# A change to a kernel

A Trainium2 kernel in raw Bass. Each change is traced through the code before it is run; then its result is given, and at the end why.

## The inputs

From the reference program:

~~~python
D_MODEL = 1024
BATCH = 1
SEQ = 256
DEPTH = 1
GRID_W = 64
CTX_LEN = 256
NA_HEADS = 8
NA_HEAD_DIM = 64
NA_WIDTH = NA_HEADS * NA_HEAD_DIM
NA_KH = 8
NA_KW = 16
DN_HEADS = 8
DN_DK = 64
DN_DV = 64
DN_QK_W = DN_HEADS * DN_DK
DN_WIDTH = DN_HEADS * DN_DV
DN_CONV_W = 2 * DN_QK_W + DN_WIDTH
DN_CHUNK = 64
CONV_K = 3
ROPE_BASE = 10000.0
EPS = 1e-6
PROJ_WIDTH = 4 * NA_WIDTH + DN_CONV_W + DN_WIDTH + 4 * DN_HEADS + 2 * D_MODEL
DEPTH_2 = 2
CHUNK = 64
SGU_GROUPS = 4
SGU_GROUP_DIM = 64
SGU_WIDTH = SGU_GROUPS * SGU_GROUP_DIM
SGU_BLOCK = 128
RET_HEADS = 4
RET_KDIM = 64
RET_VDIM = 64
POOL_WINDOWS = (2, 4, 8, 16)
POOL_GROUP_DIM = 64
POOL_WIDTH = 4 * POOL_GROUP_DIM
MLA_HEADS = 4
MLA_Q_RANK = 256
MLA_KV_RANK = 128
MLA_NOPE_DIM = 64
MLA_ROPE_DIM = 32
MLA_V_DIM = 64
Q_BLOCK = 128
N_BRANCH = 4
BRANCH_WIDTH = 256
D_FF = 2816
PLE_DIM = 256
ALPHA = (2 * DEPTH_2) ** 0.25
BETA = (8 * DEPTH_2) ** -0.25
LN_EPS = 1e-5
RMS_EPS = 1e-6
GN_EPS = 1e-5
IN_COLS = sum(IN_SIZES)
def setup_inputs(seed=0):
    out = dict(first_inputs(seed))
    for name, value in second_inputs(seed + 1).items():
        if name != "x":
            out[name + "_2"] = value
    return out
def setup_inputs(seed=0):
    import zlib
    import numpy as np
    out = dict(_drawn_inputs(seed))
    spreads = {}
    factors = {'ctx': 4.095,
     'mod_b': 8.0,
     'norm_w': 8.0,
     'na_q_norm': 8.0,
     'na_k_norm': 8.0,
     'na_rpb': 8.0,
     'dn_A_log': 2.939,
     'dn_norm_w': 8.0,
     'sgu_ln_g_2': 8.0,
     'sgu_ln_b_2': 8.0,
     'sgu_b_2': 3.332,
     'pool_scale_2': 5.162,
     'mla_q_norm_2': 8.0,
     'mla_kv_norm_2': 8.0}
    for name, (base, spread) in spreads.items():
        noise = np.random.default_rng([zlib.crc32(name.encode()), seed]).standard_normal(out[name].shape)
        drawn = base * np.exp(spread * noise) if base else spread * noise
        out[name] = jnp.asarray(drawn.astype(out[name].dtype))
    for name, factor in factors.items():
        out[name] = (out[name] * factor).astype(out[name].dtype)
    return out
~~~

## The kernel

This version passes the check below. Parts that the changes do not touch are left out, as marked.

~~~python
import concourse.bass as bass
from concourse import mybir
from contextlib import ExitStack
import numpy as np
P = 128
T = 256
D = 1024
KD = D // P
LAYERS = 2
FF = 2816
FK = FF // P
FB = FF // 256
H1, HD = 8, 64
RING = 4
SLOT = 4 * 512
ALPHA = (2 * LAYERS) ** 0.25
NEG = -1e30
CONST = {}
# ... lines 19 to 51 left out
BIAS_SLOTS = (MOD_SLOTS + 24 + 1, MOD_SLOTS + 24 + 2)
# ... lines 53 to 61 left out
def build(nc, stream, const, const_2, par1, par2, ln_params, rpb_bands, x_in, ctx_in, positions, out):
# ... lines 63 to 67 left out
    AX = mybir.AxisListType.X
    ctx = ExitStack()
    with ctx:
# ... lines 71 to 73 left out
        def S(name):
            if name not in sems:
                sems[name] = ctx.enter_context(nc.semaphore(name))
            return sems[name]
# ... lines 78 to 85 left out
        def carve(at, *dims):
            n = int(np.prod(dims))
            v = arena[:, at:at + n]
            if len(dims) == 1:
                return v
            if len(dims) == 2:
                return v.rearrange("p (a b) -> p a b", b=dims[1])
            return v.rearrange("p (a b c) -> p a b c", b=dims[1], c=dims[2])
# ... lines 94 to 101 left out
        def tiny(*dims):
            n = int(np.prod(dims))
            v = small[:, small_at[0]:small_at[0] + n]
            small_at[0] += n
            assert small_at[0] <= 1376
            if len(dims) == 2:
                v = v.rearrange("p (a b) -> p a b", b=dims[1])
            if len(dims) == 3:
                v = v.rearrange("p (a b c) -> p a b c", b=dims[1], c=dims[2])
            return v
        def K(name, a=0, b=None):
            at, width = CONST[name] if name in CONST else CONST_2[name]
            return cst[:, at + a:at + (width if b is None else b)]
        def P1(name, a=0, b=None):
            at, width = PAR1[name]
# ... lines 117 to 131 left out
        Z = 24576
        hT = carve(Z, KD, 512)
# ... lines 134 to 174 left out
        bias = [ring[:, s % RING * SLOT:(s % RING + 1) * SLOT].rearrange("p (h k) -> p h k", k=256) for s in BIAS_SLOTS]
# ... lines 176 to 210 left out
        xT_hi = rounded("xT_hi", 2048, KD, T)
        xT_lo = rounded("xT_lo", 29888, KD, T)
        hfT_hi = rounded("hfT_hi", 4096, FK, T)
        hfT_lo = rounded("hfT_lo", 17600, FK, T)
# ... lines 215 to 223 stand in the diff
        pr2 = carve(13824, PAR2_COLS)
        pT_hi = rounded("pT_hi", 40448, 2, T)
        pT_lo = rounded("pT_lo", 13824 + PAR2["pT"][0], 2, T)
        gates = carve(17600, 2, 4096)
        yb = carve(31936, 2, D)
        prj = carve(36032, 2, 2208)
        yT_hi = rounded("yT_hi", 36032, KD, T)
        yT_lo = rounded("yT_lo", 38080, KD, T)
        V = 4096
# ... lines 233 to 236 left out
        def parts(j):
            s = SPLIT_SLOTS[j] % RING
            hi = w_hi_first[first_buffer[j]] if j < SPLIT_1 else w_hi[layer_buffer(j)]
            return hi, ring_lo[:, s * SLOT:(s + 1) * SLOT]
        def last_user(j):
            if j >= SPLIT_1:
                users = [i for i in range(max(SPLIT_1, j - 20), j) if layer_buffer(i) == layer_buffer(j)]
                return users[-1] if users else None
            users = [i for i in range(j) if first_buffer[i] == first_buffer[j]]
# ... lines 246 to 259 stand in the diff
        gtmp = carve(V + 4608, 256)
        dtmp = ona[:, 0, :]
        cs2 = tiny(2, 2, 48)
# ... lines 263 to 269 left out
        cr = tiny(2, 2)
        st6 = tiny(2, 12)
        mv2 = tiny(2, 2)
# ... lines 273 to 279 stand in the diff
            v = x.rearrange("p h (g x s) -> p h g x s", x=2, s=2 ** lev)
            return v[:, :, :, d, :]
        groups = {}
# ... lines 283 to 286 left out
        def take(eng, name):
            b, use = groups[name]
            eng.wait_ge(full[b], use + 1)
            return bank(b), empty[b]
        def moved(eng, name):
            b, use = groups[name]
            eng.wait_ge(empty[b], use + 1)
        def summed(eng, name):
            b, use = groups[name]
            eng.wait_ge(full[b], use + 1)
# ... lines 297 to 307 left out
        def _(pe):
# ... lines 309 to 317 left out
            def open_bank(name):
                n = len(groups)
                b, use = n % 8, n // 8
                groups[name] = (b, use)
                if use:
                    pe.wait_ge(empty[b], use)
                return bank(b), full[b]
            def owe(ins, sem=None):
# ... lines 326 to 330 left out
            def mm(o, lhsT, rhs, first=True, last=True, sem=None):
                owe(nc.tensor.matmul(o, lhsT, rhs, start=first, stop=last), sem)
            def tr(o, i, sem=None):
                owe(nc.tensor.transpose(o, i, ident), sem)
# ... lines 335 to 354 left out
            def gemm(name, lhs, tiles, nk, width=512, source=None, pairs=None):
                w, done = source or chunks(nk, width)
                outs = [open_bank((name, t)) for t in tiles]
                for k in range(nk):
                    if pairs and k % 2 == 0:
                        moved(pe, (pairs, k // 2))
                    for t, (o, sem) in zip(tiles, outs):
                        mm(o[:, 0:width], lhs[:, k, t * P:(t + 1) * P], w(k), k == 0, k == nk - 1,
                           sem if k == nk - 1 else None)
                if source is None:
                    done((name, tiles[-1]))
            def split_chunks(width=512, hold=None):
                per = SLOT // width if width == 512 else KD
                held = []
                def chunk(k):
                    if len(held) <= k // per:
                        if held and (hold is None or len(held) < hold):
                            release(SPLIT_SLOTS[held[-1]])
                        held.append(state["split"])
                        assert SPLIT_SLOTS[state["split"]] == state["slot"]
                        state["slot"] += 1
                        state["split"] += 1
                        held_half[0] = 0
                    j = held[k // per]
                    at = slice(k % per * width, (k % per + 1) * width)
                    if held_half[0] <= (at.stop - 1) // (SLOT // 2):
                        held_half[0] = (at.stop - 1) // (SLOT // 2) + 1
                        sem, before = lo_sem(j)
                        pe.wait_ge(sem, before + held_half[0])
                    hi, lo = parts(j)
                    return hi[:, at], lo[:, at]
                held_half = [0]
# ... lines 387 to 396 stand in the diff
                        wh, wl = w(base + k)
                        at = slice(t * P, (t + 1) * P)
                        o = o[:, 0:width]
                        mm(o, hi[:, k, at], wh, k == 0, False)
                        mm(o, hi[:, k, at], wl, False, False)
                        mm(o, lo[:, k, at], wh, False, k == nk - 1, sem if k == nk - 1 else None)
                if source is None:
                    done((name, tiles[-1]))
            def split_products(o, sem, hi, lo, t, k, wh, wl, first, last):
# ... lines 406 to 408 left out
                mm(o, lo[:, k, at], wh, False, last, sem if last else None)
            def tile_gemm(name, hi, lo, features=None, between=None):
                w, done = split_chunks(hold=1)
                outs = [open_bank((name, t)) for t in range(2)]
                for t, (o, sem) in enumerate(outs):
                    for k in range(KD):
# ... lines 415 to 418 left out
                        split_products(o, sem, hi, lo, t, k, *w(k), k == 0, k == KD - 1)
# ... lines 420 to 423 left out
            def normed_features(k):
                o, sem = open_bank(("xnT", k))
                for t in range(4):
                    tr(o[:, t * P:(t + 1) * P], xn[:, t, k * P:(k + 1) * P], sem if t == 3 else None)
# ... lines 428 to 459 left out
            for blk in range(3):
                pair = [split_slot(), split_slot()]
                for j in range(4):
                    c = blk * 4 + j
                    o, sem = open_bank(("dn", c))
                    for part in (("high", "low", "rest") if c == 0 else ("both", "low")):
                        for k in range(KD):
# ... lines 467 to 470 left out
                            hi, lo = parts(s)
                            last = k == KD - 1 and part == ("rest" if c == 0 else "low")
# ... lines 473 to 495 left out
            hi, lo = parts(s)
# ... lines 497 to 686 left out
            def to_features(name, src, ready, count=None, quarters=range(4)):
                for q in quarters:
                    pe.wait_ge(S(ready), count or 2 * (q // 2) + 2)
                    o, sem = open_bank((name, q))
                    for j in range(2):
                        for t in range(2):
                            k = 2 * q + j
                            tr(o[:, (2 * j + t) * P:(2 * j + t + 1) * P], src(t, k), sem if j and t else None)
            def branch(br, cb, between=None):
# ... lines 696 to 746 left out
            def tile_features(name, ready, t):
                for b in range(2):
                    pe.wait_ge(S(ready), t + 1)
                    o, sem = open_bank((name, t, b))
                    for i in range(4):
                        k = 4 * b + i
                        tr(o[:, i * P:(i + 1) * P], xtok[:, t, k * P:(k + 1) * P], sem if i == 3 else None)
            def ffn(L, f):
                def hidden(cb):
                    for t in range(2):
                        moved(pe, ((f"up{L}{f}", cb), t))
                    o, sem = open_bank((f"hT{L}{f}", cb))
                    for j in range(2):
                        for t in range(2):
                            tr(o[:, (2 * j + t) * P:(2 * j + t + 1) * P], hh[:, cb % 2, t, j * P:(j + 1) * P],
                               sem if j and t else None)
                for cb in range(FB):
                    if f == 1 and cb == 0 and L:
                        tile_gemm((f"up{L}{f}", cb), xT_hi, xT_lo, f"xT{L}0", lambda: tile_features(f"xT{L}0", f"x{L}0", 1))
                    else:
                        split_gemm((f"up{L}{f}", cb), xT_hi, xT_lo, [0, 1], KD,
# ... lines 768 to 778 stand in the diff
                    for t, (o, sem) in enumerate(outs):
                        split_products(o, sem, hfT_hi, hfT_lo, t, k, *w(FK + k), k == 0, False)
                for t, (o, sem) in enumerate(outs):
                    for k in range(tail, FK):
                        split_products(o, sem, hfT_hi, hfT_lo, t, k, *w(FK + k), False, k == FK - 1)
# ... lines 784 to 786 left out
            for L in range(LAYERS):
# ... lines 788 to 806 left out
                for t in range(2):
                    pe.wait_ge(S(f"rqk{L}"), t + 1)
                    o, sem = open_bank((f"rT{L}", t))
                    for j in range(4):
                        tr(o[:, j * P:(j + 1) * P], prj[:, t, 512 + j * P:512 + (j + 1) * P], sem if j == 3 else None)
# ... lines 812 to 824 left out
                for t in range(2):
                    pe.wait_ge(S(f"cn{L}"), t + 1)
                    o, sem = open_bank((f"cT{L}", t))
                    for j in range(3):
                        tr(o[:, j * P:(j + 1) * P], prj[:, t, 1792 + j * P:1792 + (j + 1) * P], sem if j == 2 else None)
# ... lines 830 to 849 left out
                for t in range(2):
                    o, sem = open_bank((f"py{L}", t))
# ... lines 852 to 856 left out
                for t in range(2):
                    o, sem = open_bank((f"ry{L}", t))
                    for h in range(4):
                        v0, v1 = (prj[:, s, 1024 + h * 64:1024 + (h + 1) * 64] for s in range(2))
                        oh = o[:, h * 64:(h + 1) * 64]
                        mm(oh, RP[:, h, t * P:(t + 1) * P], v0, True, t == 0, sem if t == 0 and h == 3 else None)
# ... lines 863 to 920 stand in the diff
                split_gemm((f"pp{L}", 0), pT_hi, pT_lo, [0, 1], 2, 512, source)
                tile_features(f"xT{L}2", f"x{L}2", 0)
                split_gemm((f"pp{L}", 1), pT_hi, pT_lo, [0, 1], 2, 512, source, 2)
                source[1](((f"pp{L}", 1), 1))
                tile_gemm((f"pg{L}", 0), xT_hi, xT_lo, f"xT{L}2", lambda: tile_features(f"xT{L}2", f"x{L}2", 1))
# ... lines 926 to 931 left out
        def _(sp):
# ... lines 933 to 957 left out
        def _(pool):
# ... lines 959 to 1042 left out
        def _(act):
            chain = [0]
            def note(ins):
                chain[0] += 1
                ins.then_inc(S("act_chain"), 1)
            def link(ins):
                note(ins)
                act.wait_ge(S("act_chain"), chain[0])
            A = nc.scalar.activation
            def copy(o, i):
                return A(o, i, ACT.Copy)
            def by128(ps):
                return ps.rearrange("p (a b) -> p a b", b=P)
            def evacuate(name, o, view=None):
                ps, free = take(act, name)
                copy(o, ps if view is None else view(ps)).then_inc(free, 1)
# ... lines 1059 to 1062 left out
            for t in range(4):
                src = xtok[:, t, :] if t < 2 else ctxtok[:, t - 2, :]
# ... lines 1065 to 1071 left out
            def head(upto):
                while headed[0] < upto:
                    j = headed[0]
                    slot = SPLIT_SLOTS[j]
                    loaded(act, slot)
                    if last_user(j) is not None:
                        freed(act, SPLIT_SLOTS[last_user(j)])
                    if j == 8:
                        act.wait_ge(S("conv_act"), 12)
                    if j == 9:
                        summed(act, ("dnt", 11))
                    for i in range(2):
                        at = (slot % RING) * SLOT + i * SLOT // 2
                        copy(parts(j)[0][:, i * SLOT // 2:(i + 1) * SLOT // 2], ring[:, at:at + SLOT // 2])\
                            .then_inc(S("w_hi_done"), 1)
                    headed[0] += 1
# ... lines 1088 to 1225 left out
            by256 = lambda ps: ps.rearrange("p (a b) -> p a b", b=T)
# ... lines 1227 to 1232 left out
            def ffn(L, f, j, after):
                for cb in range(FB + 1):
                    if cb < FB:
                        head(j + 2 * cb + 4)
                        for t in range(2):
                            if cb >= 2:
                                moved(act, ((f"up{L}{f}", cb - 2), t))
                            ps, _ = take(act, ((f"up{L}{f}", cb), t))
                            A(hs[:, cb % 2, t, :], ps[:, 0:256], ACT.Silu).then_inc(S(f"silu{L}{f}"), 1)
                    if cb:
                        ps, _ = take(act, (f"hT{L}{f}", cb - 1))
                        copy(hfT_hi[:, 2 * cb - 2:2 * cb, :], by256(ps)).then_inc(S(f"hT_hi{L}{f}"), 1)
                head(after)
            def features_hi(L, which, t):
                for b in range(2):
                    ps, _ = take(act, (f"xT{L}{which}", t, b))
                    copy(xT_hi[:, 4 * b:4 * b + 4, t * P:(t + 1) * P], by128(ps)).then_inc(S(f"xT_hi{L}{which}"), 1)
            def norm_root(L, which, t):
                root(f"var{L}{which}", t + 1, rst[:, t, 0:1], mv2[:, t, 1:2], eps_ln)
            for L in range(LAYERS):
# ... lines 1253 to 1255 left out
                if L == 0:
                    head(j1 + 2)
                    for q in range(4):
                        ps, _ = take(act, ("xT00", q))
                        copy(xT_hi[:, 2 * q:2 * q + 2, :], by256(ps)).then_inc(S("xT_hi00"), 1)
# ... lines 1261 to 1270 left out
                for t in range(2):
                    ps, free = take(act, ((f"in{L}", 0), t))
                    A(prj[:, t, 0:512], ps, ACT.Gelu_apprx_tanh).then_inc(free, 1)
# ... lines 1274 to 1277 left out
                for t in range(2):
                    ps, free = take(act, ((f"in{L}", 2), t))
                    copy(prj[:, t, 1024:1280], ps[:, 0:256])
                    A(prj[:, t, 1280:1536], ps[:, 256:512], ACT.Silu).then_inc(free, 1)
# ... lines 1282 to 1289 left out
                for t in range(2):
                    moved(act, ((f"in{L}", 4), t))
                    act.wait_ge(S(f"rqk{L}"), 2)
                    link(A(rot[:, 0, 0:256], prj[:, t, 1792:2048], ACT.Square, accum_out=cr[:, t, 0:1]))
                    link(A(rot[:, 0, 256:384], prj[:, t, 2048:2176], ACT.Square, accum_out=cr[:, t, 1:2]))
                    link(A(css2[:, t, 0:1], cr[:, t, 0:1], ACT.Sqrt, bias=eps6, scale=1.0 / 256))
# ... lines 1296 to 1302 stand in the diff
                gate(0)
                gate(1)
                for t in range(2):
                    evacuate((f"rT{L}", t), rT[:, :, t * P:(t + 1) * P], by128)
                for q in range(2):
                    ps, free = take(act, (f"pl{L}", q))
                    copy(plT[0:64, 2 * q:2 * q + 2, :], by256(ps)[0:64]).then_inc(free, 1)
# ... lines 1310 to 1313 left out
                for t in range(2):
                    ps, free = take(act, (f"mq{L}", t))
                    A(mla_q[:, t, :], ps[:, 0:384], ACT.Copy, scale=96 ** -0.5).then_inc(free, 1)
                    ps, free = take(act, (f"mkv{L}", t))
# ... lines 1318 to 1357 stand in the diff
                norm_root(L, 2, 1)
                for cb in range(2):
                    for t in range(2):
                        evacuate(((f"pp{L}", cb), t), ple[:, t, cb * 512:(cb + 1) * 512])
                head(at + 36)
                features_hi(L, 2, 1)
                for cb in range(2):
                    head(at + 38 + 2 * cb)
                    for t in range(2):
                        ps, free = take(act, ((f"pg{L}", cb), t))
                        A(ple_gate[:, t, cb * 512:(cb + 1) * 512], ps, ACT.Sigmoid).then_inc(free, 1)
                ahead = 2 * (L + 1 < LAYERS)
# ... lines 1370 to 1378 left out
        def _(dve):
            chain = [0]
            def note(ins):
                chain[0] += 1
                ins.then_inc(S("dve_chain"), 1)
            def link(ins):
                note(ins)
                dve.wait_ge(S("dve_chain"), chain[0])
            V_ = nc.vector
            def mul(o, a, b):
                return V_.tensor_tensor(o, a, b, ALU.mult)
            def add(o, a, b):
                return V_.tensor_tensor(o, a, b, ALU.add)
            def sub(o, a, b):
                return V_.tensor_tensor(o, a, b, ALU.subtract)
# ... lines 1394 to 1419 left out
            for t in range(4):
                src = xtok[:, t, :] if t < 2 else ctxtok[:, t - 2, :]
                V_.tensor_scalar(xn[:, t, :], src, rs1[:, t:t + 1], None, ALU.mult).then_inc(S("xn"), 1)
            parted = [0]
            def part(upto):
                while parted[0] < upto:
                    j = parted[0]
                    at = SPLIT_SLOTS[j] % RING * SLOT
                    hi, lo = parts(j)
                    for i in range(2):
                        h = slice(i * SLOT // 2, (i + 1) * SLOT // 2)
                        dve.wait_ge(S("w_hi_done"), 2 * j + i + 1)
                        sub(lo[:, h], ring[:, at + h.start:at + h.stop], hi[:, h].bitcast(f32))\
                            .then_inc(S("w_lo_done"), 1)
                    parted[0] += 1
            def gate_row(i):
# ... lines 1436 to 1438 left out
                for j in range(4):
                    k = i % 2 * 4 + j
                    w = gate_w[i][:, j, :] if i < 3 or j < 2 else gate_w[4][:, j - 2, :]
                    if k:
                        ins = V_.scalar_tensor_tensor(acc, w, silu_c[:, k, 0:1], acc, ALU.mult, ALU.add)
                    else:
                        ins = V_.tensor_scalar(acc, w, silu_c[:, k, 0:1], None, ALU.mult)
# ... lines 1446 to 1458 left out
            for k in range(6):
                ps, free = take(dve, ("xnT", k))
                for i in range(2):
                    ins = V_.tensor_scalar(hT[:, k, i * T:(i + 1) * T], ps[:, i * T:(i + 1) * T],
# ... lines 1463 to 1688 left out
            def gated(br, cb, t):
                ps, free = take(dve, (f"u{br}{cb}", t))
                gt = gates1[:, t, br * 1024 + cb * 512:br * 1024 + (cb + 1) * 512]
# ... lines 1692 to 1757 left out
            by256 = lambda ps: ps.rearrange("p (a b) -> p a b", b=T)
            def features_lo(L, which, t):
                for b in range(2):
                    ps, free = take(dve, (f"xT{L}{which}", t, b))
                    dve.wait_ge(S(f"xT_hi{L}{which}"), 2 * t + b + 1)
                    at = slice(4 * b, 4 * b + 4), slice(t * P, (t + 1) * P)
                    sub(xT_lo[(slice(None),) + at], ps.rearrange("p (a b) -> p a b", b=P),
                        xT_hi[(slice(None),) + at].bitcast(f32)).then_inc(free, 1)
            def residual(L, which, name, t, cb, scale):
                ps, free = take(dve, ((name, cb), t))
                xs = xtok[:, t, cb * 512:(cb + 1) * 512]
                V_.scalar_tensor_tensor(xs, ps, scale / ALPHA, xs, ALU.mult, ALU.add).then_inc(free, 1)
# ... lines 1770 to 1774 left out
            def layer_norm(L, which, t):
                nxt = f"x{L}{which}" if which < 3 else f"x{L + 1}0"
# ... lines 1777 to 1784 left out
                V_.scalar_tensor_tensor(xs, xs, rst[:, t, 0:1], lnp[:, 1, :], ALU.mult, ALU.add).then_inc(S(nxt), 1)
                dve.wait_ge(S(nxt), t + 1)
# ... lines 1787 to 1792 stand in the diff
                layer_norm(L, which, 1)
                if nxt:
                    part(ahead)
                    features_lo(*nxt, 1)
            def ffn(L, f, j, after):
                def hidden_lo(cb):
                    ps, free = take(dve, (f"hT{L}{f}", cb))
                    dve.wait_ge(S(f"hT_hi{L}{f}"), cb + 1)
                    hi = hfT_hi[:, 2 * cb:2 * cb + 2, :]
                    sub(hfT_lo[:, 2 * cb:2 * cb + 2, :], by256(ps), hi.bitcast(f32)).then_inc(free, 1)
# ... lines 1803 to 1811 left out
                        hidden_lo(cb - 1)
                hidden_lo(FB - 1)
# ... lines 1814 to 1821 stand in the diff
                j1 = SPLIT_1 + L * SPLIT_L
                at = j1 + SPLIT_FFN
                j2 = at + 38
                if L == 0:
                    part(j1 + 1)
                    for q in range(4):
                        ps, free = take(dve, ("xT00", q))
                        dve.wait_ge(S("xT_hi00"), q + 1)
                        pair = slice(2 * q, 2 * q + 2)
                        sub(xT_lo[:, pair, :], by256(ps), xT_hi[:, pair, :].bitcast(f32)).then_inc(free, 1)
# ... lines 1832 to 1835 left out
                sub(pT_lo, par("pT").rearrange("p (k t) -> p k t", t=T), pT_hi.bitcast(f32)).then_inc(S(f"pT_lo{L}"), 1)
# ... lines 1837 to 1868 left out
                for t in range(2):
# ... lines 1870 to 1873 left out
                    V_.scalar_tensor_tensor(prj[:, t, 2048:2176], prj[:, t, 2048:2176], css2[:, t, 1:2],
                                            par("kv_norm"), ALU.mult, ALU.mult).then_inc(S(f"cn{L}"), 1)
# ... lines 1876 to 1886 left out
                for t in range(2):
                    ps, free = take(dve, (f"sgu{L}", t))
# ... lines 1889 to 1895 stand in the diff
                    ps, free = take(dve, (f"rs{L}", h))
                    mul(RP[:, h, :], ps[:, 0:384], K("ret_mask", h * 384, (h + 1) * 384)).then_inc(free, 1)
# ... lines 1898 to 1912 left out
                for t in range(2):
                    ps, free = take(dve, (f"py{L}", t))
                    mul(yb[:, t, 512:768], ps[:, 0:256], par("pool_scale")).then_inc(free, 1)
                for t in range(2):
# ... lines 1917 to 1921 left out
                    link(V_.tensor_reduce(g4[:, t, 4:8], heads(y), AX, ALU.add))
                    link(V_.tensor_scalar(g4[:, t, 4:8], g4[:, t, 4:8], 1.0 / 64, None, ALU.mult))
                    link(sub(heads(y), heads(y), wide(g4[:, t, 4:8], 64)))
# ... lines 1925 to 1985 stand in the diff
                part(at + 35)
                norm_tiles(L, 2, f"wo{L}", 1.0, (L, 2), at + 36)
# ... lines 1988 to 1999 left out
        def _(sp):
# ... lines 2001 to 2020 left out
def column_blocks(w, width=512):
    return [w[k:k + P, c:c + width] for c in range(0, w.shape[1], width) for k in range(0, w.shape[0], P)]
# ... lines 2023 to 2064 left out
    for name, (at, width) in CONST.items():
        blob[:, at:at + width] = c[name]
    blob_2 = np.zeros((P, CONST_COLS - CONST_COMMON), f)
    for name, (at, width) in CONST_2.items():
# ... lines 2069 to 2072 left out
    for name, (at, width) in layout.items():
# ... lines 2074 to 2077 left out
def layout(x):
# ... lines 2079 to 2083 left out
    pieces = [column_blocks(mod[:, :2 * D]), column_blocks(dn), np.concatenate([b, a], axis=1),
              column_blocks(naq), column_blocks(nak), column_blocks(nav), column_blocks(naz), column_blocks(dnz),
              column_blocks(gna), column_blocks(gdn), column_blocks(x["w_o_dn"][0]), column_blocks(x["w_o_na"][0]),
              column_blocks(x["w_out"][0][:512]), column_blocks(x["w_out"][0][512:])]
# ... lines 2088 to 2096 stand in the diff
    col = lambda v: v.reshape(-1, P).T
    par1 = blob_of(PAR1, PAR1_COLS, {
        "c": np.stack([col(x["c"][0]), col(x["c_ctx"])], axis=2).reshape(P, 16), "mod_b": col(x["mod_b"][0]),
# ... lines 2100 to 2131 left out
~~~

## The check

Each version is built for the chip and then run in the instruction-level simulator with its race detector on. The run must end, and the outputs must be finite and agree with the reference within bounds. A version can fail by a data race, a semaphore race, a deadlock, NaN or inf, wrong values, a read of memory that it has not written, or a refusal by the build. The simulator fills memory that was never written with NaN and refuses most reads of bytes that still belong to an earlier tile.

## Change 1, to the kernel above

~~~diff
--- before.py
+++ after.py
@@ -215,9 +215,13 @@
         w_hi = [rounded(f"w_hi_{i}", at, SLOT) for i, at in enumerate((25792, 27840, 31936, 33984))]
         def layer_buffer(j):
             L, i = divmod(j - SPLIT_1, SPLIT_L)
-            if 43 <= i < 58 or L == 0 and i < 2:
+            if 44 <= i < 52:
+                return (1, 3, 0)[(i - 44) % 3]
+            if 52 <= i < 57:
                 return i % 2
-            return (2, 3, 0, 1)[i % 4]
+            if L == 0 and i < 2:
+                return 1 - i
+            return (1, 2, 3, 0)[i % 4]
         hs = carve(9728, 2, 2, 256)
         hh = carve(10752, 2, 2, 256)
         lnp = carve(11776, 2, D)
@@ -246,14 +250,15 @@
             return users[-1] if users else None
         plT = carve(V + 3584, 4, T)
         cT = carve(V + 4608, 3, T)
-        mla_q = carve(V + 5376, 2, 384)
-        mla_k = carve(V + 6144, 2, 384)
-        mv = carve(V + 6912, 2, 256)
+        mla_q = carve(V + 5632, 2, 384)
+        mla_k = carve(V + 6400, 2, 384)
+        mv = carve(V + 7168, 2, 256)
         mqT = carve(33984, 4, T)
         mkT = carve(35008, 4, T)
-        msc = carve(V, 2, 384)
-        mpT = carve(V + 1024, 2, 384)
-        merged = carve(9728, 2, D)
+        msc = carve(V, 4, 384)
+        mpT = carve(V + 5632, 4, 384)
+        y3 = carve(V, 2, 256)
+        merged = gates[:, :, 0:D]
         ple = carve(23232, 2, D)
         rot = carve(V + 3584, 2, 512)
         ple_gate = carve(21184, 2, D)
@@ -273,7 +278,7 @@
         rst = tiny(2, 2)
         g4 = tiny(2, 8)
         g4b = tiny(2, 8)
-        mmx = tiny(2, 2)
+        mmx = tiny(4, 2)
         msum = tiny(4, 2)
         minv = tiny(4, 2)
         def changing(x, d, lev):
@@ -387,10 +392,12 @@
                 def done(name=None, i=-1):
                     release(SPLIT_SLOTS[held[i]], name)
                 return chunk, done
-            def split_gemm(name, hi, lo, tiles, nk, width=512, source=None, base=0, pairs=None):
+            def split_gemm(name, hi, lo, tiles, nk, width=512, source=None, base=0, pairs=None, between=None):
                 w, done = source or split_chunks(width)
                 outs = [open_bank((name, t)) for t in tiles]
                 for k in range(nk):
+                    if between and k == 4:
+                        between()
                     if pairs and k % 2 == 0:
                         moved(pe, (pairs, k // 2))
                     for t, (o, sem) in zip(tiles, outs):
@@ -768,11 +775,9 @@
                                    pairs=f"xT{L}0" if f == 1 and cb == 0 else None)
                     if cb:
                         hidden(cb - 1)
-                hidden(FB - 1)
-                for cb in range(FB):
-                    moved(pe, (f"hT{L}{f}", cb))
                 w, done = source = split_chunks(hold=FB - 1)
-                split_gemm((f"down{L}{f}", 0), hfT_hi, hfT_lo, [0, 1], FK, 512, source)
+                split_gemm((f"down{L}{f}", 0), hfT_hi, hfT_lo, [0, 1], FK, 512, source, 0, f"hT{L}{f}",
+                           lambda: hidden(FB - 1))
                 outs = [open_bank(((f"down{L}{f}", 1), t)) for t in range(2)]
                 tail = FK - 8
                 for k in range(tail):
@@ -863,58 +868,62 @@
                         if t:
                             mm(oh, RP[:, h, T:384], v1, False, True, sem if h == 3 else None)
                 split_gemm((f"g{L}", 4), xT_hi, xT_lo, [0, 1], KD)
-                split_gemm((f"g{L}", 5), xT_hi, xT_lo, [0, 1], KD)
+                def mixer_features(q, src):
+                    o, sem = open_bank((f"yT{L}", q))
+                    for j in range(2):
+                        for t in range(2):
+                            tr(o[:, (2 * j + t) * P:(2 * j + t + 1) * P], src[:, t, j * P:(j + 1) * P],
+                               sem if j and t else None)
+                def branch_product(n):
+                    moved(pe, (f"yT{L}", n))
+                    source = split_chunks()
+                    for cb in range(2):
+                        split_gemm((f"br{L}{n}", cb), yT_hi[:, 2 * n:2 * n + 2, :], yT_lo[:, 2 * n:2 * n + 2, :],
+                                   [0, 1], 2, 512, source, 2 * cb)
+                    source[1](((f"br{L}{n}", 1), 1))
+                pe.wait_ge(S(f"ysgu{L}"), 2)
+                mixer_features(0, yb[:, :, 0:256])
                 for w_, src in ((0, mla_q), (1, mla_k)):
                     for t in range(2):
                         pe.wait_ge(S(f"mqk{L}"), t + 1)
                         o, sem = open_bank((f"mT{L}", w_, t))
                         for h in range(4):
                             tr(o[0:96, h * P:(h + 1) * P], src[:, t, h * 96:(h + 1) * 96], sem if h == 3 else None)
-                split_gemm((f"g{L}", 6), xT_hi, xT_lo, [0, 1], KD)
+                branch_product(0)
+                split_gemm((f"g{L}", 5), xT_hi, xT_lo, [0, 1], KD)
                 for w_ in range(2):
                     for t in range(2):
                         moved(pe, (f"mT{L}", w_, t))
-                def mla_scores(h):
+                for h in range(4):
                     o, sem = open_bank((f"ms{L}", h))
                     mm(o[:, 0:P], mqT[0:96, h, 0:P], mkT[0:96, h, 0:P])
                     mm(o[:, P:384], mqT[0:96, h, P:T], mkT[0:96, h, :], sem=sem)
-                def mla_probs(h):
+                pe.wait_ge(S(f"yret{L}"), 2)
+                mixer_features(1, yb[:, :, 256:512])
+                for t in range(2):
+                    moved(pe, (f"py{L}", t))
+                mixer_features(2, yb[:, :, 512:768])
+                split_gemm((f"g{L}", 6), xT_hi, xT_lo, [0, 1], KD)
+                for h in range(4):
                     pe.wait_ge(S(f"mP{L}"), h + 1)
                     o, sem = open_bank((f"mpT{L}", h))
                     for k in range(3):
-                        tr(o[:, k * P:(k + 1) * P], msc[:, h % 2, k * P:(k + 1) * P], sem if k == 2 else None)
-                def mla_out(h):
+                        tr(o[:, k * P:(k + 1) * P], msc[:, h, k * P:(k + 1) * P], sem if k == 2 else None)
+                branch_product(1)
+                for h in range(4):
                     moved(pe, (f"mpT{L}", h))
                     o, sem = open_bank((f"mo{L}", h))
-                    mm(o[:, 0:64], mpT[:, h % 2, 0:P], mv[:, 0, h * 64:(h + 1) * 64])
-                    mm(o[:, 64:128], mpT[:, h % 2, P:T], mv[:, 0, h * 64:(h + 1) * 64], True, False)
-                    mm(o[:, 64:128], mpT[:, h % 2, T:384], mv[:, 1, h * 64:(h + 1) * 64], False, True, sem)
-                mla_scores(0)
-                mla_scores(1)
+                    mm(o[:, 0:64], mpT[:, h, 0:P], mv[:, 0, h * 64:(h + 1) * 64])
+                    mm(o[:, 64:128], mpT[:, h, P:T], mv[:, 0, h * 64:(h + 1) * 64], True, False)
+                    mm(o[:, 64:128], mpT[:, h, T:384], mv[:, 1, h * 64:(h + 1) * 64], False, True, sem)
                 split_gemm((f"g{L}", 7), xT_hi, xT_lo, [0, 1], KD)
-                mla_probs(0)
-                mla_scores(2)
-                mla_probs(1)
-                mla_scores(3)
-                mla_out(0)
-                mla_probs(2)
-                mla_out(1)
-                mla_probs(3)
-                mla_out(2)
-                mla_out(3)
-                to_features(f"yT{L}", lambda t, k: yb[:, t, k * P:(k + 1) * P], f"y{L}", 4)
-                for q in range(4):
-                    moved(pe, (f"yT{L}", q))
-                for n in range(4):
-                    source = split_chunks()
-                    for cb in range(2):
-                        split_gemm((f"br{L}{n}", cb), yT_hi[:, 2 * n:2 * n + 2, :], yT_lo[:, 2 * n:2 * n + 2, :],
-                                   [0, 1], 2, 512, source, 2 * cb)
-                    source[1](((f"br{L}{n}", 1), 1))
-                to_features(f"mgT{L}", lambda t, k: merged[:, t, k * P:(k + 1) * P], f"mg{L}", 4)
-                for q in range(4):
-                    moved(pe, (f"mgT{L}", q))
-                split_gemm((f"wo{L}", 0), yT_hi, yT_lo, [0, 1], KD)
+                for h in range(4):
+                    moved(pe, (f"mo{L}", h))
+                mixer_features(3, y3)
+                branch_product(2)
+                branch_product(3)
+                to_features(f"mgT{L}", lambda t, k: merged[:, t, k * P:(k + 1) * P], f"mg{L}")
+                split_gemm((f"wo{L}", 0), yT_hi, yT_lo, [0, 1], KD, pairs=f"mgT{L}")
                 tile_gemm((f"wo{L}", 1), yT_hi, yT_lo)
                 pe.wait_ge(S(f"pT_lo{L}"), 1)
                 source = split_chunks()
@@ -1296,7 +1305,7 @@
                     A(css2[:, t, 1:2], cr[:, t, 1:2], ACT.Sqrt, bias=eps6, scale=1.0 / 128)\
                         .then_inc(S(f"crt{L}"), 1)
                 def gate(b):
-                    head(at + 13 + 2 * b)
+                    head(at + min(13 + 2 * b, 21))
                     for t in range(2):
                         ps, free = take(act, ((f"g{L}", b), t))
                         A(gates[:, t, b * 512:(b + 1) * 512], ps, ACT.Sigmoid).then_inc(free, 1)
@@ -1318,40 +1327,38 @@
                     kv = by128(ps)
                     copy(mla_k[:, t, :].rearrange("p (h e) -> p h e", e=96)[:, :, 0:64], kv[:, :, 0:64])
                     copy(mv[:, t, :].rearrange("p (h e) -> p h e", e=64), kv[:, :, 64:128]).then_inc(free, 1)
+                def evacuate_hi(name, q):
+                    ps, _ = take(act, (f"{name}{L}", q))
+                    copy(yT_hi[:, 2 * q:2 * q + 2, :], by256(ps)).then_inc(S(f"{name}_hi{L}"), 1)
                 gate(4)
-                gate(5)
                 for t in range(2):
                     root(f"gn{L}", t + 1, g4b[:, t, 0:4], g4[:, t, 0:4], eps5, 1.0 / 64)
+                evacuate_hi("yT", 0)
                 for w_, dst in ((0, mqT), (1, mkT)):
                     for t in range(2):
                         ps, free = take(act, (f"mT{L}", w_, t))
                         copy(dst[0:96, :, t * P:(t + 1) * P], by128(ps)[0:96]).then_inc(free, 1)
-                gate(6)
-                def exps(h):
+                head(at + 23)
+                gate(5)
+                head(at + 24)
+                evacuate_hi("yT", 1)
+                evacuate_hi("yT", 2)
+                for h in range(4):
                     act.wait_ge(S(f"mmx{L}"), h + 1)
                     for t, (a, b) in enumerate(((0, P), (P, 384))):
-                        ins = A(msc[:, h % 2, a:b], msc[:, h % 2, a:b], ACT.Exp, bias=mmx[:, h % 2, t:t + 1],
+                        ins = A(msc[:, h, a:b], msc[:, h, a:b], ACT.Exp, bias=mmx[:, h, t:t + 1],
                                 accum_out=msum[:, h, t:t + 1])
                     ins.then_inc(S(f"mP{L}"), 1)
-                def probs(h):
-                    if h >= 2:
-                        summed(act, (f"mo{L}", h - 2))
-                    evacuate((f"mpT{L}", h), mpT[:, h % 2, :], lambda ps: ps[:, 0:384])
-                exps(0)
-                exps(1)
+                head(at + 26)
+                gate(6)
+                for h in range(4):
+                    evacuate((f"mpT{L}", h), mpT[:, h, :], lambda ps: ps[:, 0:384])
+                head(at + 29)
                 gate(7)
-                probs(0)
-                exps(2)
-                probs(1)
-                exps(3)
-                probs(2)
-                probs(3)
-                for name in ("yT", "mgT"):
-                    if name == "mgT":
-                        head(at + 31)
-                    for q in range(4):
-                        ps, _ = take(act, (f"{name}{L}", q))
-                        copy(yT_hi[:, 2 * q:2 * q + 2, :], by256(ps)).then_inc(S(f"{name}_hi{L}"), 1)
+                evacuate_hi("yT", 3)
+                head(at + 31)
+                for q in range(4):
+                    evacuate_hi("mgT", q)
                 head(at + 35)
                 norm_root(L, 2, 0)
                 features_hi(L, 2, 0)
@@ -1787,6 +1794,8 @@
             def norm_tiles(L, which, name, scale, nxt, ahead):
                 residual(L, which, name, 0, 1, scale)
                 layer_norm(L, which, 0)
+                if nxt:
+                    part(ahead - 1)
                 residual(L, which, name, 1, 1, scale)
                 if nxt:
                     features_lo(*nxt, 0)
@@ -1814,8 +1823,8 @@
                 part(j + 2 * FB + 8)
                 for t in range(2):
                     residual(L, 2 * f - 1, f"down{L}{f}", t, 0, 0.5)
-                part(after)
                 last = f == 2 and L + 1 == LAYERS
+                part(after if last else after - 1)
                 norm_tiles(L, 2 * f - 1, f"down{L}{f}", 0.5, None if last else (L, 1) if f == 1 else (L + 1, 0), after + 1)
             for L in range(LAYERS):
                 par = lambda name: pr2[:, PAR2[name][0]:PAR2[name][0] + PAR2[name][1]]
@@ -1889,7 +1898,7 @@
                     o = heads(yb[:, t, 0:256])
                     add(o, heads(ps[:, 0:256]), wide(par("sgu_bias"), 64)).then_inc(free, 1)
                     moved(dve, (f"sgu{L}", t))
-                    note(mul(yb[:, t, 0:256], yb[:, t, 0:256], prj[:, t, 0:256]))
+                    mul(yb[:, t, 0:256], yb[:, t, 0:256], prj[:, t, 0:256]).then_inc(S(f"ysgu{L}"), 1)
                 part(at + 17)
                 dve.wait_ge(S("const2_in"), 16)
                 for h in range(4):
@@ -1925,61 +1934,69 @@
                     link(mul(gtmp, y, y))
                     link(V_.tensor_reduce(g4[:, t, 0:4], heads(gtmp), AX, ALU.add))
                     V_.tensor_scalar(g4[:, t, 4:8], g4[:, t, 0:4], 0.0, None, ALU.mult).then_inc(S(f"gn{L}"), 1)
-                part(at + 23)
+                def feature_lo(name, q):
+                    ps, free = take(dve, (f"{name}{L}", q))
+                    dve.wait_ge(S(f"{name}_hi{L}"), q + 1)
+                    pair = slice(2 * q, 2 * q + 2)
+                    sub(yT_lo[:, pair, :], by256(ps), yT_hi[:, pair, :].bitcast(f32)).then_inc(free, 1)
+                def gated_branch(n, cb):
+                    for t in range(2):
+                        ps, free = take(dve, ((f"br{L}{n}", cb), t))
+                        gt = gates[:, t, n * 1024 + cb * 512:n * 1024 + (cb + 1) * 512]
+                        o = merged[:, t, cb * 512:(cb + 1) * 512]
+                        mul(gt, ps, gt).then_inc(free, 1)
+                        if n:
+                            moved(dve, ((f"br{L}{n}", cb), t))
+                            ins = add(o, o, gt)
+                            if n == 3:
+                                ins.then_inc(S(f"mg{L}"), 1)
+                            else:
+                                link(ins)
+                feature_lo("yT", 0)
                 for t in range(2):
                     y = yb[:, t, 256:512]
                     dve.wait_ge(S(f"gn{L}_root"), t + 1)
                     link(V_.reciprocal(g4b[:, t, 0:4], g4b[:, t, 0:4]))
                     link(mul(heads(y), heads(y), wide(g4b[:, t, 0:4], 64)))
-                    mul(y, y, prj[:, t, 1280:1536]).then_inc(S(f"y{L}"), 1)
-                part(at + 25)
-                for h in range(5):
-                    if h < 4:
-                        if h == 2:
-                            part(at + 27)
-                        if h >= 2:
-                            summed(dve, (f"mpT{L}", h - 2))
-                        ps, free = take(dve, (f"ms{L}", h))
-                        s = msc[:, h % 2, :]
-                        add(s, ps[:, 0:384], K("mla_mask")).then_inc(free, 1)
-                        moved(dve, (f"ms{L}", h))
-                        note(V_.tensor_reduce(mmx[:, h % 2, 0:1], s[:, 0:P], AX, ALU.max, negate=True))
-                        V_.tensor_reduce(mmx[:, h % 2, 1:2], s[:, P:384], AX, ALU.max, negate=True)\
-                            .then_inc(S(f"mmx{L}"), 1)
+                    mul(y, y, prj[:, t, 1280:1536]).then_inc(S(f"yret{L}"), 1)
+                gated_branch(0, 0)
+                gated_branch(0, 1)
+                part(at + 23)
+                part(at + 24)
+                feature_lo("yT", 1)
+                feature_lo("yT", 2)
+                for h in range(4):
+                    ps, free = take(dve, (f"ms{L}", h))
+                    s = msc[:, h, :]
+                    add(s, ps[:, 0:384], K("mla_mask")).then_inc(free, 1)
+                    moved(dve, (f"ms{L}", h))
+                    note(V_.tensor_reduce(mmx[:, h, 0:1], s[:, 0:P], AX, ALU.max, negate=True))
+                    V_.tensor_reduce(mmx[:, h, 1:2], s[:, P:384], AX, ALU.max, negate=True)\
+                        .then_inc(S(f"mmx{L}"), 1)
+                part(at + 26)
+                part(at + 27)
+                gated_branch(1, 0)
+                gated_branch(1, 1)
                 for h in range(4):
                     dve.wait_ge(S(f"mP{L}"), h + 1)
                     link(V_.reciprocal(minv[:, h, :], msum[:, h, :]))
                     ps, free = take(dve, (f"mo{L}", h))
                     for t in range(2):
-                        ins = V_.tensor_scalar(yb[:, t, 768 + h * 64:832 + h * 64], ps[:, t * 64:t * 64 + 64],
+                        ins = V_.tensor_scalar(y3[:, t, h * 64:(h + 1) * 64], ps[:, t * 64:t * 64 + 64],
                                                minv[:, h, t:t + 1], None, ALU.mult)
                     ins.then_inc(free, 1)
-                V_.tensor_scalar(g4, g4, 0.0, None, ALU.mult).then_inc(S(f"y{L}"), 2)
-                def feature_lo(name):
-                    for q in range(4):
-                        ps, free = take(dve, (f"{name}{L}", q))
-                        dve.wait_ge(S(f"{name}_hi{L}"), q + 1)
-                        pair = slice(2 * q, 2 * q + 2)
-                        sub(yT_lo[:, pair, :], by256(ps), yT_hi[:, pair, :].bitcast(f32)).then_inc(free, 1)
-                feature_lo("yT")
-                for n in range(4):
-                    part(at + 28 + n)
-                    for cb in range(2):
-                        for t in range(2):
-                            ps, free = take(dve, ((f"br{L}{n}", cb), t))
-                            gt = gates[:, t, n * 1024 + cb * 512:n * 1024 + (cb + 1) * 512]
-                            o = merged[:, t, cb * 512:(cb + 1) * 512]
-                            if n == 0:
-                                mul(o, ps, gt).then_inc(free, 1)
-                            else:
-                                mul(gt, ps, gt).then_inc(free, 1)
-                                moved(dve, ((f"br{L}{n}", cb), t))
-                                ins = add(o, o, gt)
-                                if n == 3:
-                                    ins.then_inc(S(f"mg{L}"), 1)
-                                else:
-                                    link(ins)
-                feature_lo("mgT")
+                part(at + 29)
+                feature_lo("yT", 3)
+                gated_branch(2, 0)
+                gated_branch(2, 1)
+                part(at + 30)
+                gated_branch(3, 0)
+                feature_lo("mgT", 0)
+                feature_lo("mgT", 1)
+                gated_branch(3, 1)
+                part(at + 31)
+                feature_lo("mgT", 2)
+                feature_lo("mgT", 3)
                 part(at + 33)
                 for t in range(2):
                     residual(L, 2, f"wo{L}", t, 0, 1.0)
@@ -2088,9 +2105,11 @@
     for L in range(LAYERS):
         w = x["w_in_2"][L]
         down = column_blocks(x["ffn1_down_2"][L]), column_blocks(x["ffn2_down_2"][L])
+        gate = column_blocks(w[:, 2208:])
+        branch = [column_blocks(x["w_branch_2"][L, n]) for n in range(4)]
         pieces += [up_blocks(x["ffn1_up_2"][L]), down[0],
-                   column_blocks(w[:, :2048]), w[:, 2048:2208], column_blocks(w[:, 2208:]),
-                   [c for n in range(4) for c in column_blocks(x["w_branch_2"][L, n])],
+                   column_blocks(w[:, :2048]), w[:, 2048:2208],
+                   gate[:40], branch[0], gate[40:56], branch[1], gate[56:], branch[2], branch[3],
                    column_blocks(x["w_out_2"][L]), column_blocks(x["w_ple_2"][L]), column_blocks(x["w_ple_gate_2"][L]),
                    up_blocks(x["ffn2_up_2"][L]), down[1]]
     pieces.append(column_blocks(mod[:, 2 * D:]))
~~~

### Trace

1. The diff, in order.
 - `layer_buffer`: new map from slot to rounded weight buffers 0..3 (25792, 27840, 31936, 33984).
 - Carves: mla_q/mla_k/mv move, msc and mpT grow to 4 heads, y3 is new at V, merged becomes `gates[:, :, 0:D]`; mmx grows by 4 columns.
 - `split_gemm` gains `between` at k == 4; the FFN down product starts before hidden(10), with pairs on hT.
 - PE mixer: branch products sit among gates 5 to 7, with semaphores ysgu and yret; wo is paired on mgT.
 - ACT: new `head` counts, evacuate_hi per quarter. DVE: feature_lo and gated_branch per quarter, with moved `part` calls.
 - Host: weights reordered.

2. Slot numbering. One FFN is 22 + 11 = 33 slots, so at = j1+33. Input is at+0..8 and gates 0..4 are at+9..18. `gate[:40], branch[0], gate[40:56], branch[1], gate[56:]` gives br0 at+19, g5 at+20,21, g6 at+22,23, br1 at+24, g7 at+25,26, br2 at+27, br3 at+28, wo at+29..32, pp at+33, pg at+34..37. PE consumes g4, br0, g5, g6, br1, g7, br2, br3, wo. The orders match, and `base` 2*cb fits two k blocks per column block.

3. Weight buffers against yb (31936..33984, buffer 2) and mqT/mkT (33984..36032, buffer 3). i = slot-j1. i=41 gives 2, 42 gives 3, 43 gives 0, 44..51 give 1,3,0,1,3,0,1,3, 52..56 give 0,1,0,1,0, 57 gives 2, 58 gives 3, 59 gives 0.
 - Does i=41 (in4) outlive the first yb write? DVE writes yb at sgu, after its kv normalisation, which uses in4 output. Closed.
 - Does i=51 (g4) meet mqT? ACT writes mqT after `take` of mT, issued after g4 on PE; the Trainium skill's TensorE page says matmuls complete in program order. Closed.
 - i=57 overwrites yb in `head(at + 26)`. ACT has already passed `evacuate_hi("yT", 2)`, whose full count follows all three yb transposes. Closed.
 - i=58 overwrites mqT/mkT in the same call, after `mmx` reached 4, so all ms matmuls are done. Closed.

4. yT_hi (36032..38080) and yT_lo (38080..40128) alias prj (36032, two rows of 2208). Quarter 0 is now written before yret reads `prj[:, t, 1280:1536]`. Does it hit? hi q0 is 36032..36544, prj t0 columns 0..511. lo q0 is 38080..38592, prj t0 2048..2207 and t1 0..351. Gate reads are 37312..37568 and 39520..39776. No overlap. The sgu factor reads columns 0:256 before ysgu. hi q2 (37056..37568) and lo q2 (39104..39616) do overlap the gate, but PE's `pe.wait_ge(S(f"yret{L}"), 2)` precedes yT1 and yT2. The rope part 2176:2208 is read in unprinted lines; mqk production comes earlier in DVE's flow. No printed read is violated.

5. V region. mla_q V+5632..6400, mla_k ..7168, mv ..7680, absolute 11776, exactly where lnp starts. mpT V+5632..7168 covers mla_q and mla_k only; it is written after PE's mT transposes. msc V..V+1536 is written after ms is full, behind the retention products on PE. y3 V..V+512 overlays msc head 0 and part of 1; DVE writes it after mo h is full, and PE issues all four mpT transposes earlier. Closed.

6. merged on gates. n=0 writes `mul(gt, ps, gt)` in place, and gt is columns 0:1024, exactly merged. n=1..3 add after `moved`. ACT sigmoid order: g4,g5 before yT1 hi; g6,g7 before yT3 hi; DVE waits on those counts before gated_branch 2 and 3. ple and ple_gate alias gates later, after mgT is transposed. Closed.

7. Bank chain from g4=0,1: yT0 2, mT 3..6, br0 7..10, g5 11,12, ms 13..16, yT1 17, yT2 18, g6 19,20, mpT 21..24, br1 25..28, mo 29..32, g7 33,34, yT3 35, br2 36..39, br3 40..43, mgT 44..47, wo 48... Each needs the one eight earlier: ms 15 needs br0 7 (gated_branch(0,0)), yT1 needs 9, br1 25 needs 17, g7 33 needs 25. Every drainer on ACT or DVE comes before it needs that opener. No cycle.

8. head/part chain. head(at+23) needs at+19 and at+20 released: br0 needs yT0 lo and at+19 lo; at+20 is released at chunk 4 of g5, by the matmul behind the wait on at+21, whose hi needs at+19 released but not at+20. part(at+23) supplies at+21. head(at+24) needs at+21, then part(at+24). head(at+26) needs old slots only. part(at+27) needs at+26 hi, from head(at+29), reached after mpT evacuation; at+28 there needs at+24 released, which br1 does with bank space free. part(at+29), part(at+30) with head(at+31), part(at+31) follow. No cycle. at+19 and at+20 lo must come from `part` calls in unprinted lines between part(at+17) and gn; the two-step ladder 17, …, 23 suggests 19 and 21, but they are not visible.

9. mg counts. `to_features` waits 2 for q0,q1 and 4 for q2,q3. gated_branch(3,0) gives 2 (columns 0:512), (3,1) gives 2 more. PE has issued both br3 products already. mgT hi/lo overwrite yT after br3 matmuls. The pairs wait at k=0,2,4,6 covers quarters 0..3. Closed.

10. FFN. Down 0 starts at slot j+22; hidden(10) is issued at k=4, before w(4). hfT quarter 10 is awaited at k=20, opened by then. ACT's head(j+24) at cb=10 covers hi j+22 before it takes hT10. DVE takes hT10 in hidden_lo(FB-1), before `part(j + 2 * FB + 8)`; lo j+22 must come from the loop's `part`, in unprinted lines. If that ladder stopped at j+22, PE and DVE would wait on each other; nothing printed shows that, and ACT's ladder reaches two slots beyond.

11. norm_tiles: part(after-1), then part(ahead-1)=part(after), then part(after+1). ACT performs head(after) before the norm root, so no new wait is circular. Removed S("y") has no printed waiter left; ysgu and yret each reach 2. Removing `note` lowers both the chain count and its waits. L=0 buffers 1,0 are the same two spaces as before, merely swapped; i=2 now takes buffer 3, after xT00 has been evacuated. mmx adds 4 columns under the 1376 assertion; the total cannot be formed.

12. Weighing. The riskiest new access is the early yT quarter 0 over prj, closed by its column ranges and by the yret wait before quarters 1 and 2; the reuse of yb by slot at+24 is closed by the take of yT2. The remaining doubt is a deadlock through unprinted `part` calls, in the FFN tail first. Nothing printed fails, so the forecast is a pass.

Verdict before the run: it passes the check (chance of passing: 77 in 100).

### Result

The version passed the check. It also gave the right result on a Trainium2 chip.

## Why change 1 passed

A near version deadlocked:

~~~text
DeadlockException: Deadlock detected!
simulate(): machine quiescent with 45 timeline(s) still parked — deadlock:
  core 0 I-12562: parked on SemWait { wait: SyncWait { sync_type: semaphore, id: 242, ant_name: Some("var13"), wait_mode: sem_ge_imm, wait_value: Some(1), wait_reg: None }, receive_overhead_ns: 8 }
  core 0 I-15932: parked on SemWait { wait: SyncWait { sync_type: semaphore, id: 103, ant_name: Some("bank3_full"), wait_mode: sem_ge_imm, wait_value: Some(86), wait_reg: None }, receive_overhead_ns: 7 }
[cut]
~~~

From that version to this one:

~~~diff
--- before.py
+++ after.py
@@ -1795,4 +1795,6 @@
                 residual(L, which, name, 0, 1, scale)
                 layer_norm(L, which, 0)
+                if nxt:
+                    part(ahead - 1)
                 residual(L, which, name, 1, 1, scale)
                 if nxt:
@@ -1822,6 +1824,6 @@
                 for t in range(2):
                     residual(L, 2 * f - 1, f"down{L}{f}", t, 0, 0.5)
-                part(after - 1)
                 last = f == 2 and L + 1 == LAYERS
+                part(after if last else after - 1)
                 norm_tiles(L, 2 * f - 1, f"down{L}{f}", 0.5, None if last else (L, 1) if f == 1 else (L + 1, 0), after + 1)
             for L in range(LAYERS):
~~~

It holds because the last FFN still gets every low weight part. `ahead = 2 * (L + 1 < LAYERS)` suggests that nothing follows that FFN in the split order; the value passed as `after` is not printed. Its last down slot is then `after - 1`, and its low half exists only after `part(after)`.

In `norm_tiles`, both new and old look-ahead calls sit under `if nxt:`. For `f == 2 and L + 1 == LAYERS`, `nxt` is None, so neither runs. `part(after if last else after - 1)` is the line that fills the gap.

The near version had `part(after - 1)` for every FFN. PE would wait in `pe.wait_ge(sem, before + held_half[0])` for the last slot. DVE would wait for the down product, likely at `bank3_full` 86. ACT would wait on `var13` 1, which is layer 1, which = 3, exactly the last norm. Earlier norms evidently completed. The call added under `if nxt:` does not run in the failing case, so it is not the cure for this message. The rule comes from the code; the message names the semaphores but not the missing `part`.

The trace in hindsight. The forecast was right, but the trace missed the place the near run exposes. Step 11 is false for the last FFN: "norm_tiles: part(after-1), then part(ahead-1)=part(after), then part(after+1)". There the calls are `part(after)` before `norm_tiles` and none inside, since `nxt` is None; it never tested the `last` choice. Slot, buffer, column and bank numbers in steps 2 to 7 recount correctly. Steps 8 and 10 left the low parts of at+19, at+20 and j+22 to unprinted lines; the pass settles those doubts, on the chip too. Step 4's remark on the rope columns also rested on unprinted reads.

To carry over. When a look-ahead conversion is moved into a helper under a condition, run the last caller, where the condition is false, and check that the remaining call still covers the final slot its own product consumes.
